# A change to a kernel

A Trainium2 kernel in raw Bass. Each change is traced through the code before it is run; then its result is given, and at the end why.

## The inputs

From the reference program:

~~~python
D_MODEL = 1024
BATCH = 1
SEQ = 256
DEPTH = 2
GRID_W = 64
CTX_LEN = 256
N_HEADS = 16
QK_NOPE = 64
QK_ROPE = 32
ROPE_FREQS = QK_ROPE // 4
V_HEAD = 64
Q_LORA = 256
KV_LORA = 128
ROPE_THETA = 10000.0
ATTN_DIM = N_HEADS * V_HEAD
SM_SCALE = (QK_NOPE + QK_ROPE) ** -0.5
Q_BLOCK = 128
F_GROUPS = 4
F_GROUP_DIM = 128
FOURIER_DIM = F_GROUPS * F_GROUP_DIM
OFF_KV = Q_LORA
OFF_KR = OFF_KV + KV_LORA
OFF_F = OFF_KR + QK_ROPE
OFF_G = OFF_F + FOURIER_DIM
IN_COLS = OFF_G + 2 * D_MODEL
D_FF = 2816
N_EXPERTS = 8
TOP_K = 2
D_FF_EXPERT = 3584
N_DENSE = (DEPTH + 1) // 2
N_MOE = DEPTH // 2
ALPHA = (2 * DEPTH) ** 0.25
BETA = (8 * DEPTH) ** -0.25
LN_EPS = 1e-6
RMS_EPS = 1e-6
kernel_name = "hybrid_mla_fnet_moe_diffusion_block"
_drawn_inputs = setup_inputs
def setup_inputs(seed: int = 0) -> dict:
    key = jax.random.key(seed)
    ks = jax.random.split(key, 32)
    def nrm(k, shape, scale):
        return jax.random.normal(k, shape, jnp.float32) * scale
    D = D_MODEL
    return {
        "x": nrm(ks[0], (BATCH, SEQ, D), 1.0),
        "c": nrm(ks[1], (BATCH, D), 1.0),
        "ctx": nrm(ks[2], (BATCH, CTX_LEN, D), 1.0),
        "c_ctx": nrm(ks[3], (D,), 1.0),
        "w_mod": nrm(ks[4], (DEPTH, D, 6 * D), 0.5 * D ** -0.5),
        "b_mod": nrm(ks[5], (DEPTH, 6 * D), 0.02),
        "w_in": nrm(ks[6], (DEPTH, D, IN_COLS), D ** -0.5),
        "g_q": 1.0 + nrm(ks[7], (DEPTH, Q_LORA), 0.02),
        "w_uq": nrm(ks[8], (DEPTH, Q_LORA, N_HEADS * (QK_NOPE + QK_ROPE)), Q_LORA ** -0.5),
        "g_kv": 1.0 + nrm(ks[9], (DEPTH, KV_LORA), 0.02),
        "w_uk": nrm(ks[10], (DEPTH, KV_LORA, N_HEADS * QK_NOPE), KV_LORA ** -0.5),
        "w_uv": nrm(ks[11], (DEPTH, KV_LORA, N_HEADS * V_HEAD), BETA * KV_LORA ** -0.5),
        "w_ao": nrm(ks[12], (DEPTH, ATTN_DIM, D), ATTN_DIM ** -0.5),
        "w_fo": nrm(ks[13], (DEPTH, FOURIER_DIM, D), BETA * FOURIER_DIM ** -0.5),
        "w_out": nrm(ks[14], (DEPTH, D, D), BETA * D ** -0.5),
        "ln1_g": 1.0 + nrm(ks[15], (DEPTH, D), 0.02),
        "ln1_b": nrm(ks[16], (DEPTH, D), 0.02),
        "ln2_g": 1.0 + nrm(ks[17], (DEPTH, D), 0.02),
        "ln2_b": nrm(ks[18], (DEPTH, D), 0.02),
        "w_ff_gate": nrm(ks[19], (N_DENSE, D, D_FF), D ** -0.5),
        "w_ff_up": nrm(ks[20], (N_DENSE, D, D_FF), BETA * D ** -0.5),
        "w_ff_down": nrm(ks[21], (N_DENSE, D_FF, D), BETA * D_FF ** -0.5),
        "w_router": nrm(ks[22], (N_MOE, D, N_EXPERTS), D ** -0.5),
        "b_router": nrm(ks[23], (N_MOE, N_EXPERTS), 0.01),
        "w_e_gate": nrm(ks[24], (N_MOE, N_EXPERTS, D, D_FF_EXPERT), D ** -0.5),
        "w_e_up": nrm(ks[25], (N_MOE, N_EXPERTS, D, D_FF_EXPERT), BETA * D ** -0.5),
        "w_e_down": nrm(ks[26], (N_MOE, N_EXPERTS, D_FF_EXPERT, D), BETA * D_FF_EXPERT ** -0.5),
    }
def setup_inputs(seed=0):
    import zlib
    import numpy as np
    out = dict(_drawn_inputs(seed))
    spreads = {}
    factors = {'ctx': 8.0,
     'c_ctx': 8.0,
     'b_mod': 8.0,
     'g_q': 8.0,
     'w_uq': 8.0,
     'g_kv': 8.0,
     'w_uk': 8.0,
     'w_uv': 6.343,
     'w_ao': 6.248,
     'b_router': 57.254}
    for name, (base, spread) in spreads.items():
        noise = np.random.default_rng([zlib.crc32(name.encode()), seed]).standard_normal(out[name].shape)
        drawn = base * np.exp(spread * noise) if base else spread * noise
        out[name] = __import__('jax').numpy.asarray(drawn.astype(out[name].dtype))
    for name, factor in factors.items():
        out[name] = (out[name] * factor).astype(out[name].dtype)
    return out
~~~

## The kernel

This version passes the check below. Parts that the changes do not touch are left out, as marked.

~~~python
from contextlib import ExitStack
import numpy as np
import concourse.bass as bass
from concourse import mybir
ALU = mybir.AluOpType
ACT = mybir.ActivationFunctionType
AX = mybir.AxisListType
F32 = mybir.dt.float32
F32R = mybir.dt.float32r
I32 = mybir.dt.int32
U32 = mybir.dt.uint32
P = 128
D = 1024
KD = D // P
# ... lines 15 to 18 left out
DEPTH = 2
HEADS = 16
NOPE = 64
ROPE = 32
QK = NOPE + ROPE
VH = 64
# ... lines 25 to 31 left out
OFF_G = OFF_F + FG * FC
# ... lines 33 to 35 left out
D_FE = 3584
# ... lines 37 to 44 left out
NFC = D_FE // 512
JOB_CHUNKS = 6 * NFC
E_SLOTS = SLOTS + 2
assert JOB_CHUNKS % E_SLOTS == 0 and JOB_CHUNKS % HIS == 0
LIGHT = {"h": P // 2, "q": P // 4}
HALVES = {c: P // m for c, m in LIGHT.items()}
SECOND = P // 2
HEAVY = P + SECOND
# ... lines 53 to 65 left out
S_GQ = S_C + 2 * KD
S_GKV = S_GQ + 2 * DEPTH
# ... lines 68 to 95 left out
BLOCKS = {True: block_order("hhqhqhqhqhhqqq"), False: block_order("q" * NFC)}
def expert_plan(two):
    after = [[] for _ in range(JOB_CHUNKS)]
    amid = [[] for _ in range(JOB_CHUNKS)]
    def put(t, *steps):
        after[t].extend(steps)
    def light(c, b, gate, up, down):
        put(gate, ("lgate", c, b))
        put(up, ("lup", c, b))
        amid[down].append(("lturn", c, b))
        put(down, ("ldown", c, b))
# ... lines 107 to 114 stand in the diff
    put(8, ("turn_sel",))
    put(9, ("turn_lsel", first))
    if two:
        put(10, ("turn_lsel", "q"))
    for i, (c, b) in enumerate(BLOCKS[two]):
        if two:
            at = 3 * i + (i < NFC)
            light(c, b, at, at + 1, at + 2)
        else:
            light(c, b, 6 * b + 1, 6 * b + 2, 6 * b + 4)
    if two:
        put(33, ("spread", "h", 0))
        amid[34].append(("spread", "h", 1))
        put(34, ("spread", "h", 2))
        amid[35].append(("spread", "h", 3))
    for fc in range(NFC):
        up = CHUNK_OF[("up", fc, 0)]
        put(up, ("sig", fc))
        if two:
            put(up + 1, ("sig2", fc))
        put(up + 2, ("act", fc))
    for fc in range(NFC):
        t = 6 * fc + 5 if fc < NFC - 1 else JOB_CHUNKS - 4
        put(t, ("turn", fc))
# ... lines 139 to 145 stand in the diff
        plan.append(("second", t))
        if t and ("low", t - 1) not in plan:
            plan.append(("low", t - 1))
        plan += amid[t]
        plan.append(("high", t))
        plan += after[t]
    return plan + [("low", JOB_CHUNKS - 1)]
def body_chunks(plan):
    chunks, freed = [], []
    for step in plan:
# ... lines 156 to 159 left out
        elif step[0] in ("lgate", "lup", "ldown"):
# ... lines 161 to 174 left out
def ring_chunks(w):
# ... lines 176 to 184 left out
    for l in range(DEPTH):
# ... lines 186 to 199 left out
        for u, (kind, jj) in enumerate(MERGE):
            src, k, c0 = {"ga": (w_in, KD, OFF_G), "gf": (w_in, KD, OFF_G + D), "ao": (w["w_ao"][l], KD, 0),
# ... lines 202 to 227 left out
def merged_plan(l):
# ... lines 229 to 238 left out
    for i in range(len(tiles) + 4):
# ... lines 240 to 249 left out
        g, at = divmod(i, per_group)
# ... lines 251 to 255 left out
def build(nc, w, out):
    ctx = ExitStack()
    with ctx:
        def sem(name):
            return ctx.enter_context(nc.semaphore(name))
# ... lines 261 to 276 left out
        reg_a = ctx.enter_context(nc.sbuf_tensor("reg_a", [P, 4096], F32))
# ... lines 278 to 280 left out
        lat_kv = ctx.enter_context(nc.sbuf_tensor("lat_kv", [P, NTOK], F32))
        at_lat = nc.sbuf_base - 4 * NTOK
        lat_q = ctx.enter_context(nc.sbuf_tensor("lat_q", [P, 2, NTOK], F32))
# ... lines 284 to 287 left out
        gate1 = ctx.enter_context(nc.sbuf_tensor("gate1", [P, 2, D], F32))
        gate2 = ctx.enter_context(nc.sbuf_tensor("gate2", [P, 2, D], F32))
        c_act = ctx.enter_context(nc.sbuf_tensor("c_act", [P, KD, 32], F32))
        modcol = ctx.enter_context(nc.sbuf_tensor("modcol", [P, DEPTH, 4, KD, 2], F32))
# ... lines 292 to 298 left out
        psum = ctx.enter_context(nc.psum_tensor("psum", [P, 8, 512], F32))
# ... lines 300 to 325 left out
        xn = reg_a[:, 2048:4096].rearrange("p (b n) -> p b n", b=2)
# ... lines 327 to 360 left out
        xg_mod = gate1[:, :, 0:512]
# ... lines 362 to 372 left out
        xn_of = [xn, reg_q[:, 10240:12288].rearrange("p (b n) -> p b n", b=2), xn_2, xn]
        at = [0]
        def part(n):
            at[0] += n
            return reg_q[:, at[0] - n:at[0]]
        e_sig, e_tmp, e_a = part(512), part(512), part(512)
        e_sig2, e_tmp2, e_a2 = part(256), part(256), part(256)
        l_sig, l_tmp, l_a = part(256), part(256), part(256)
        a2_t = part(4 * P).rearrange("p (b i n) -> p b i n", b=2, i=2)
        la_t = part(2 * P).rearrange("p (i n) -> p i n", i=2)
        x2 = part(KD * SECOND).rearrange("p (k n) -> p k n", k=KD)
# ... lines 384 to 391 stand in the diff
        at[0] = 8192
        gate_l = {"h": part(512), "q": part(256)}
        route_c = part(R_END)
# ... lines 395 to 401 left out
        rt = part(1460)
# ... lines 403 to 436 left out
        def job_counts(eng):
            eng.wait_ge(route_ready, 1)
            twos = eng.value_load(n_jobs_i[0:1, 0:1], min_val=1, max_val=3)
            ones = eng.value_load(n_jobs_i[0:1, 1:2], min_val=1, max_val=8)
            return twos, ones, eng.snap(twos + ones)
        def slot_at(at, top=NSLOT - 1):
            return nc.s_assert_within(at, 0, top, skip_runtime_bounds_check_because=
                                      "the loops' counts add up to fewer than NSLOT slots")
        def in_body(eng, two, g, twos):
            if two:
                return g * BODY[True], g * TURNS[True]
            return (eng.snap(g * BODY[False] + twos * (BODY[True] - BODY[False])),
# ... lines 449 to 454 stand in the diff
        slot_free = sem("slot_free")
        hi_ok = sem("hi_ok")
        lo_dve, lo_pool = sem("lo_dve"), sem("lo_pool")
# ... lines 458 to 496 left out
        fg_mm, fu_mm, fg_sig, fa_done = sem("fg_mm"), sem("fu_mm"), sem("fg_sig"), sem("fa_done")
        fd_mm = sem("fd_mm")
        r_mm, r_taken, route_ready = sem("r_mm"), sem("r_taken"), sem("route_ready")
# ... lines 500 to 506 stand in the diff
        at_mm, at_ok, at_lo_ok = sem("at_mm"), sem("at_ok"), sem("at_lo_ok")
        turn2_mm, a2t_ok = sem("turn2_mm"), sem("a2t_ok")
        st_mm, st_ok = sem("st_mm"), sem("st_ok")
        x_scaled, y_gated = sem("x_scaled"), sem("y_gated")
        y_zero, yhi_ok, y_dve, y2_ok = sem("y_zero"), sem("yhi_ok"), sem("y_dve"), sem("y2_ok")
# ... lines 512 to 518 stand in the diff
        l_st_mm, l_st_ok = of_light("l_st_mm"), of_light("l_st_ok")
        l_sc_mm, l_sc_ok = of_light("l_sc_mm"), of_light("l_sc_ok")
        chunks = ring_chunks(w)
        n_static = len(chunks)
        index_of = {name: n for n, (name, _) in enumerate(chunks)}
        arrive = []
        per_slot = [0] * max(RING.values())
        for n, (_, dmas) in enumerate(chunks):
            per_slot[n % SLOTS] += 16 * len(dmas)
            arrive.append(per_slot[n % SLOTS])
        is_split = [name[0] in SPLIT for name, _ in chunks]
# ... lines 530 to 566 left out
        def _(sp):
# ... lines 568 to 576 left out
            def load(n):
# ... lines 578 to 582 left out
                for c0, shape, src in chunks[n][1]:
                    sp.dma_start(slot_view(n, c0, shape), src).then_inc(landed[n % SLOTS], 16)
# ... lines 585 to 599 left out
            def pair_body(two, g, twos, total):
                base, _ = in_body(sp, two, g, twos)
                at = {"e": g, **{c: slot_at(light_at(two, c, g, twos, total)) for c in (("h", "q") if two else ("q",))}}
# ... lines 603 to 620 left out
            twos, ones, total = job_counts(sp)
# ... lines 622 to 630 left out
        def _(pe):
            pending = []
            def mm(o, lhs, rhs, start, stop, sig=None, free=None, **kw):
                ins = pe.matmul(o, lhs, rhs, start=start, stop=stop, **kw)
                if free is not None:
                    pending.append(free)
                if sig is not None:
                    ins.then_inc(sig, 1)
                elif pending:
                    ins.then_inc(pending.pop(0), 1)
                return ins
# ... lines 642 to 690 left out
            def turn_first(t):
# ... lines 692 to 695 left out
                for half in range(2):
# ... lines 697 to 699 left out
                    ins.then_inc(xn_turned[half], 1)
            def turn_tiles(use):
                _, _, tiles = ln_uses[use]
                for i, t in enumerate(tiles):
                    n = tiles_before[use] + i
                    pe.wait_ge(xn_ready, n + 1)
                    for half in range(2):
# ... lines 707 to 712 left out
                        ins.then_inc(xn_turned[half], 1)
# ... lines 714 to 775 left out
            def attention(l):
# ... lines 777 to 780 left out
                def fill(g, i):
# ... lines 782 to 796 left out
                    elif i in (1, 2):
                        c0 = 4 * ROPE + (i - 1) * P
# ... lines 799 to 801 left out
                    elif i in (3, 5):
                        c0 = 0 if i == 3 else P
# ... lines 804 to 813 left out
                def score(c):
                    u, g, h, _, s, qt = tiles[c]
# ... lines 816 to 834 left out
                def pv(u):
# ... lines 836 to 840 left out
                    for k in range(nt):
                        for h in range(2):
                            c0 = (2 * pair + h) * VH
# ... lines 844 to 855 left out
            def merge(l):
# ... lines 857 to 859 left out
                for u, (kind, jj) in enumerate(MERGE):
# ... lines 861 to 866 left out
                    for i in range(2):
# ... lines 868 to 872 left out
                        for k in range(kn):
# ... lines 874 to 877 left out
                            elif kind == "ao":
                                part = (k >= 4) + (k >= 7)
# ... lines 880 to 890 left out
            def output_projection(l):
                pe.wait_ge(mod_done, mod_at[(l, 11)] + 1)
                for dh in range(2):
                    for kk in range(2):
# ... lines 895 to 898 left out
                        for i, t in enumerate(range(t0[l], TT)):
                            cols = slice(t * P, (t + 1) * P)
# ... lines 901 to 906 left out
            def dense_mixer():
# ... lines 908 to 924 left out
                for dh in range(2):
                    for i, (fg, n) in enumerate(DOWN):
# ... lines 927 to 933 left out
                        for f, t in order:
                            pe.wait_ge(as_hi, dh * FT + f + 1)
                            pe.wait_ge(as_lo, dh * FT + f + 1)
                            cols = slice(t * P, (t + 1) * P)
# ... lines 938 to 941 left out
            def router():
# ... lines 943 to 949 left out
                mm(psum[:, 2, 0:NE], tri, taken[:, 0, :], start=True, stop=True)
                mm(psum[:, 3, 0:NE], one.to_broadcast([P, P]), taken[:, 0, :], start=True, stop=False)
                mm(psum[:, 3, 0:NE], tri, taken[:, 1, :], start=False, stop=True)
# ... lines 953 to 970 stand in the diff
                rows = slice(dh * SECOND, (dh + 1) * SECOND)
                mm(psum[:, bank, :], sel_slot[:, t, :], y_hi[:, cols], start=True, stop=False)
                mm(psum[:, bank, :], sel_slot[:, t, :], y_lo[:, cols], start=False, stop=not two,
# ... lines 974 to 976 left out
            def spread(c, n, banks):
                t, dh = divmod(n, 2)
                m = LIGHT[c]
                for i, bank in enumerate(banks):
                    at = len(banks) * dh + i
# ... lines 982 to 984 left out
            def pair_body(two, g, twos, total):
                base, turns = in_body(pe, two, g, twos)
                j42, j7 = g * JOB_CHUNKS, g * NFC
# ... lines 988 to 995 left out
                def second(t):
                    kind, fc, h = JOB_ORDER[t]
                    slot = arrived_at("e", t)
                    if kind == "gate" and h == 0:
# ... lines 1000 to 1006 stand in the diff
                        pe.wait_ge(a2t_ok, j7 + (fc + 1))
                        v = e_slot[slot].rearrange("p (f n) -> p f n", f=2)
                        for f in range(2):
                            side, i = divmod(2 * h + f, 2)
                            for dh in range(2):
                                end = f == 1 and dh == 1
                                mm(psum[dh * SECOND:(dh + 1) * SECOND, 6, :],
                                   a2_t[:, fc % 2, i, side * SECOND:(side + 1) * SECOND],
                                   v[:, f, dh * 512:(dh + 1) * 512], start=(fc == 0 and h == 0 and f == 0),
                                   stop=(fc == NFC - 1 and h == 1 and f == 1), sig=second_mm if end else None,
# ... lines 1017 to 1019 left out
                    c0 = 0 if kind == "gate" else 256
# ... lines 1021 to 1038 left out
                def high(t):
                    kind, fc, h = JOB_ORDER[t]
                    if h == 0:
                        if kind == "down":
                            pe.wait_ge(at_ok, j7 + (fc + 1))
                            pe.wait_ge(at_lo_ok, j7 + (fc + 1))
# ... lines 1045 to 1047 left out
                        elif fc:
                            pe.wait_ge(e_tmp_ok if kind == "gate" else a_ok, j7 + fc)
# ... lines 1050 to 1067 left out
                def light(c, kind, b):
                    m = LIGHT[c]
                    tiles = HALVES[c]
                    wide = 512 // tiles
                    for h in range(2):
                        slot = arrived_at(c, CHUNK_OF[(kind, b, h)])
                        if kind == "down":
                            v = e_slot[slot].rearrange("p (f n) -> p f n", f=2)
                            per = wide // P
                            cols = D // tiles
# ... lines 1078 to 1085 left out
                        else:
                            v = e_slot[slot].rearrange("p (k n) -> p k n", k=4)
                            c0 = 0 if kind == "gate" else wide
                            for k in range(4):
                                for i in range(tiles):
                                    end = k == 3 and i == tiles - 1
                                    mm(psum[i * m:(i + 1) * m, 7, c0:c0 + wide], x_l[c][:, 4 * h + k, :],
                                       v[:, k, i * wide:(i + 1) * wide], start=(h == 0 and k == 0),
                                       stop=(h == 1 and k == 3), sig=w_used if end else None, skip_group_check=True)
                first = "h" if two else "q"
                for step in PLANS[two]:
# ... lines 1097 to 1099 left out
                            second(step[1])
                    elif op == "low":
                        low_part(step[1])
# ... lines 1103 to 1117 stand in the diff
                            pe.wait_ge(l_add_ok["q"], j7 + 1)
                            pe.wait_ge(l_st_ok["q"], g + 1)
                            pe.wait_ge(sc_ok, g * 4 + 3)
                        elif c == "q":
                            pe.wait_ge(l_sc_ok["q"], g * 4 + n)
                        elif n == 0:
                            pe.wait_ge(a2t_ok, j7 + 5)
                            pe.wait_ge(l_add_ok["h"], j7 + NFC)
# ... lines 1126 to 1145 left out
                    elif op == "turn_lsel":
# ... lines 1147 to 1149 left out
                        else:
                            pe.wait_ge(l_st_ok[first], g + 1)
                        for t in range(2):
                            ins = pe.transpose(psum[:, 3, t * P:(t + 1) * P], sel_tok_l[c][:, t, :], ident)
                        ins.then_inc(l_st_mm[c], 1)
                    elif op == "lgate":
                        _, c, b = step
                        i = BLOCKS[two].index((c, b))
                        if i:
                            c0, b0 = BLOCKS[two][i - 1]
                            pe.wait_ge(l_add_ok[c0], j7 + (b0 + 1 + (c0 == "q")))
# ... lines 1161 to 1167 stand in the diff
                        light(c, "up", b)
                    elif op == "lturn":
                        _, c, b = step
                        pe.wait_ge(l_a_ok[c], j7 + (b + 1))
# ... lines 1172 to 1174 left out
                    elif op == "ldown":
                        _, c, b = step
                        pe.wait_ge(l_at_ok[c], j7 + (b + 1))
                        light(c, "down", b)
                    elif op == "turn":
                        fc = step[1]
                        if fc == 0:
                            pe.wait_ge(l_x_ok["q"], g + 1)
# ... lines 1183 to 1186 left out
                        pe.wait_ge(a_ok, j7 + (fc + 1))
# ... lines 1188 to 1190 left out
                    elif op == "turn2":
                        fc = step[1]
                        pe.wait_ge(at_ok, j7 + (fc + 1))
                        pe.wait_ge(at_lo_ok, j7 + (fc + 1))
                        pe.wait_ge(a2_ok, j7 + (fc + 1))
                        for i in range(2):
                            ins = pe.transpose(psum[:, 3, i * P:(i + 1) * P], e_a2[:, i * P:(i + 1) * P], ident)
# ... lines 1198 to 1203 stand in the diff
            pe.wait_ge(c_ready, 1)
            turn_first(0)
            turn_first(1)
# ... lines 1207 to 1219 left out
                if l == 0:
                    dense_mixer()
                    turn_tiles(2)
# ... lines 1223 to 1231 stand in the diff
                pair_body(False, pe.snap(i + twos), twos, total)
# ... lines 1233 to 1239 stand in the diff
                    pe.wait_ge(y_dve, 2 * total + n + 1)
                scatter(n, (6, 7, 4, 5)[n], False)
                if n >= 2:
# ... lines 1243 to 1245 left out
        def _(act):
# ... lines 1247 to 1314 left out
            def modulate_first(half):
                act.wait_ge(mod_done, 2 * half + 2)
# ... lines 1317 to 1336 left out
            for l in range(DEPTH):
                a = q0[l]
                for i in range(3):
                    act.wait_ge(in_mm, 8 * l + i + 1)
                    if i < 2:
                        dst, gcol, c0 = lat_q[:, i, a:NTOK], S_GQ + 2 * l + i, a
                    else:
                        dst, gcol, c0 = lat_kv[:, :], S_GKV + l, 0
                    act.activation(dst, psum[:, i, c0:NTOK], ACT.Copy, scale=small[:, gcol:gcol + 1])
                    act.activation(squares[:, i, c0:NTOK], psum[:, i, c0:NTOK], ACT.Square).then_inc(in_act, 1)
# ... lines 1347 to 1394 left out
                def turned(c):
                    u, g, _, h, s, qt = tiles[c]
# ... lines 1397 to 1478 left out
            for c in LIGHT:
                m, wide = LIGHT[c], D // HALVES[c]
                for i in range(HALVES[c]):
                    ins = act.activation(gate_l[c][i * m:(i + 1) * m, :],
                                         gate2[i * m:(i + 1) * m, 1, i * wide:(i + 1) * wide], ACT.Copy)
# ... lines 1484 to 1499 stand in the diff
                act.activation(xg_hi[:, 0:4, :].rearrange("p k n -> p (k n)"), xg_mod[:, 0, :], ACT.Copy)\
                   .then_inc(xg_act, 1)
            def outputs_hi(i):
# ... lines 1503 to 1505 left out
            def pair_body(two, g):
                base, turns = in_body(act, two, g, twos)
                j42, j7 = g * JOB_CHUNKS, g * NFC
# ... lines 1509 to 1516 left out
                for step in PLANS[two]:
# ... lines 1518 to 1521 left out
                    elif op == "sig":
                        fc = step[1]
                        act.wait_ge(w_used, used(two, base, "e", "gate", fc))
                        if fc:
                            act.wait_ge(a_ok, j7 + fc)
                        act.activation(e_sig, psum[:, 0, :], ACT.Sigmoid).then_inc(e_sig_ok, 1)
                    elif op == "sig2":
                        fc = step[1]
                        act.wait_ge(second_mm, j42 + (CHUNK_OF[("up", fc, 1)] + 1))
                        if fc:
                            act.wait_ge(a2_ok, j7 + fc)
                        act.activation(e_sig2, psum[:, 2, 0:256], ACT.Sigmoid).then_inc(s2_ok, 1)
                    elif op == "turn":
                        fc = step[1]
                        act.wait_ge(at_mm, j7 + (fc + 1))
                        act.activation(at_hi[:, fc % 2, :, :].rearrange("p f n -> p (f n)"), psum[:, 3, :], ACT.Copy)\
                           .then_inc(at_ok, 1)
                    elif op == "turn2":
                        fc = step[1]
                        act.wait_ge(turn2_mm, j7 + (fc + 1))
                        act.activation(a2_t[:, fc % 2, :, :].rearrange("p i n -> p (i n)"), psum[:, 3, 0:2 * P], ACT.Copy)\
                           .then_inc(a2t_ok, 1)
                    elif op == "lup":
                        _, c, b = step
                        wide = 512 // HALVES[c]
                        act.wait_ge(w_used, used(two, base, c, "up", b))
                        act.activation(l_sig[:, 0:wide], psum[:, 7, 0:wide], ACT.Sigmoid).then_inc(l_sig_ok[c], 1)
                    elif op == "lturn":
                        _, c, b = step
                        n = 512 // HALVES[c] // P
                        act.wait_ge(l_turn_mm[c], j7 + (b + 1))
# ... lines 1553 to 1565 left out
        def _(dve):
# ... lines 1567 to 1571 left out
            def mod_take(b):
# ... lines 1573 to 1575 left out
                if cb in GATE_BLOCKS:
                    gate = gate1 if cb < 6 else gate2
                    c0 = (cb % 2) * 512
                    dve.tensor_copy(gate[:, 0, c0:c0 + 512], psum[:, 5, :])
                    dve.tensor_copy(gate[:, 1, c0:c0 + 512], psum[:, 6, :]).then_inc(mod_done, 1)
                else:
# ... lines 1582 to 1585 left out
                    dve.scalar_tensor_tensor(out=dst, in0=src, scalar=float(m % 2), in1=bias, op0=ALU.add,
                                             op1=ALU.add).then_inc(mod_done, 1)
# ... lines 1588 to 1603 left out
            def modulate(l, which, t, n):
                dve.wait_ge(xn_turned[1], n + 1)
                s, m = t // 2, 2 * (which - 1)
                if (l, which) == (0, 2):
                    cols = slice(t * P, (t + 1) * P)
# ... lines 1609 to 1617 left out
            def norm_b(use, t, n):
                _, _, tiles = ln_uses[use]
# ... lines 1620 to 1624 left out
            def residual(t, dh, y, gate):
                cols = slice(dh * 512, (dh + 1) * 512)
# ... lines 1627 to 1654 left out
            def modulate_first(half):
                dve.wait_ge(mod_done, 2 * half + 2)
# ... lines 1657 to 1675 left out
            for l in range(DEPTH):
# ... lines 1677 to 1691 left out
                dve.tensor_tensor(k_rope[64:96, :], rope_a[64:96, :], rope_b[64:96, :], ALU.add).then_inc(kr_sum, 1)
# ... lines 1693 to 1828 left out
            dve.memset(y_l["q"], 0.0).then_inc(l_add_ok["q"], 1)
# ... lines 1830 to 1834 left out
            dve.wait_ge(l_add_ok["q"], 1)
# ... lines 1836 to 1855 left out
            dve.tensor_tensor(taken[:, :, :], hot[:, :, 0, :], hot[:, :, 1, :], ALU.add).then_inc(r_taken, 1)
# ... lines 1857 to 1890 left out
            link(dve.tensor_scalar(place_j[:, :, NE:NJOB], place_j[:, :, 0:NE], -float(HEAVY), 0.0, ALU.add, ALU.max))
            for t in range(2):
                to_slots(job_at[:, 0, t, :], place_j[:, t, :])
            dve.tensor_scalar(job_at[:, 1, :, :], job_at[:, 0, :, :], -float(P + 1), None, ALU.add)
            link(dve.tensor_scalar(job_at[:, 0, :, :], job_at[:, 0, :, :], -1.0, None, ALU.add))
            twos, ones, total = job_counts(dve)
            def select(two, i):
                at = bass.ds(slot_at(i), 1)
                for t in range(2):
                    ins = dve.tensor_scalar(sel_tok[:, t, :], iota, job_at[:, 0, t, at], None, ALU.is_equal)
                if two:
# ... lines 1902 to 1914 stand in the diff
                dve.tensor_copy(hi[1], xg_mod[:, 1, :]).then_inc(xd_ok, 1)
                dve.wait_ge(xd_ok, i * 2 + 2)
                low(lo[1], xg_mod[:, 1, :], hi[1])
                dve.wait_ge(xg_act, i + 1)
                low(lo[0], xg_mod[:, 0, :], hi[0]).then_inc(xg_dve, 1)
            def weigh(n, src, at, done):
# ... lines 1921 to 1924 left out
                dve.scalar_tensor_tensor(out=acc, in0=src,
                                         scalar=job_w[:, t, bass.ds(slot_at(at, NSLOT), 1)],
                                         in1=acc, op0=ALU.mult, op1=ALU.add).then_inc(done, 1)
            def outputs_lo(base, i):
# ... lines 1929 to 1932 left out
                for dh in range(2):
                    dve.wait_ge(yhi_ok, 2 * i + (dh + 1))
                    cols = slice(dh * 512, (dh + 1) * 512)
                    low(y_lo[:, cols], psum[:, 4 + dh, :], y_hi[:, cols]).then_inc(y_dve, 1)
            def pair_body(two, g, i=None):
                base, _ = in_body(dve, two, g, twos)
                j42, j7 = g * JOB_CHUNKS, g * NFC
# ... lines 1940 to 1946 left out
                def light_select(c):
                    at = bass.ds(slot_at(light_at(two, c, g, twos, total)), 1)
                    for t in range(2):
                        ins = dve.tensor_scalar(sel_tok_l[c][:, t, :], iota_l[c], job_at[:, 0, t, at], None, ALU.is_equal)
                    ins.then_inc(l_sel[c], 1)
# ... lines 1952 to 1955 left out
                dve.tensor_tensor(y2, psum[:, 6, :], gate_l["h"], ALU.mult).then_inc(y2_ok, 1)
                for step in PLANS[two]:
                    op = step[0]
# ... lines 1959 to 1971 stand in the diff
                            dve.wait_ge(sc_ok, g * 4 + (n + 1))
                        dve.wait_ge(l_sc_mm[c], g * 4 + (n + 1))
                        weigh(n, psum[:, 5:7, 0:256] if c == "q" else psum[:, 3, :],
                              light_at(two, c, g, twos, total) + (c == "h"), l_sc_ok[c])
# ... lines 1976 to 1995 left out
                    elif op == "sig":
                        fc = step[1]
                        dve.wait_ge(e_sig_ok, j7 + (fc + 1))
                        dve.tensor_tensor(e_tmp, e_sig, psum[:, 0, :], ALU.mult).then_inc(e_tmp_ok, 1)
                    elif op == "sig2":
                        fc = step[1]
                        dve.wait_ge(s2_ok, j7 + (fc + 1))
                        dve.tensor_tensor(e_tmp2, e_sig2, psum[:, 2, 0:256], ALU.mult).then_inc(t2_ok, 1)
                        dve.wait_ge(t2_ok, j7 + (fc + 1))
                        if fc:
                            dve.wait_ge(turn2_mm, j7 + fc)
                        dve.tensor_tensor(e_a2, e_tmp2, psum[:, 2, 256:512], ALU.mult).then_inc(a2_ok, 1)
                    elif op == "act":
                        fc = step[1]
                        dve.wait_ge(e_tmp_ok, j7 + (fc + 1))
                        dve.wait_ge(w_used, used(two, base, "e", "up", fc))
                        if fc:
                            dve.wait_ge(at_mm, j7 + fc)
                        dve.tensor_tensor(e_a, e_tmp, psum[:, 1, :], ALU.mult).then_inc(a_ok, 1)
                    elif op == "turn":
                        fc = step[1]
                        dve.wait_ge(at_ok, j7 + (fc + 1))
                        low(at_lo[:, fc % 2, :, :].rearrange("p f n -> p (f n)"), psum[:, 3, :],
                            at_hi[:, fc % 2, :, :].rearrange("p f n -> p (f n)")).then_inc(at_lo_ok, 1)
                    elif op == "lup":
                        _, c, b = step
                        wide = 512 // HALVES[c]
                        dve.wait_ge(l_sig_ok[c], j7 + (b + 1))
                        dve.tensor_tensor(l_tmp[:, 0:wide], l_sig[:, 0:wide], psum[:, 7, 0:wide], ALU.mult)\
                            .then_inc(l_tmp_ok[c], 1)
                        dve.wait_ge(l_tmp_ok[c], j7 + (b + 1))
                        dve.tensor_tensor(l_a[:, 0:wide], l_tmp[:, 0:wide], psum[:, 7, wide:2 * wide], ALU.mult)\
                            .then_inc(l_a_ok[c], 1)
                    elif op == "ldown":
                        _, c, b = step
                        cols = D // HALVES[c]
                        dve.wait_ge(w_used, used(two, base, c, "down", b))
                        if b == 0:
                            ins = dve.tensor_copy(y_l[c], psum[:, 7, 0:cols])
                        else:
                            ins = dve.tensor_tensor(y_l[c], y_l[c], psum[:, 7, 0:cols], ALU.add)
                        if b == NFC - 1:
                            ins.then_inc(l_sum_ok[c], 1)
                            dve.wait_ge(l_sum_ok[c], g + 1)
# ... lines 2040 to 2050 stand in the diff
            with dve.Fori(0, ones) as i:
                pair_body(False, dve.snap(i + twos), i)
            outputs_lo(twos * JOB_CHUNKS + total * BODY[False], total)
            dve.wait_ge(ln_in, 32 * 4)
            for n in range(4):
# ... lines 2056 to 2059 left out
                at = 2 if n % 2 == 0 else 0
# ... lines 2061 to 2075 left out
                dve.scalar_tensor_tensor(out=src, in0=z_sb[:, t, :], scalar=ln_rstd[:, k % 4:k % 4 + 1],
                                         in1=ln_last[1], op0=ALU.mult, op1=ALU.add).then_inc(x_new, 1)
        @block.gpsimd
        def _(pool):
# ... lines 2080 to 2086 left out
            def weights_of(use, t, i):
# ... lines 2088 to 2094 left out
                pool.tensor_tensor(x_res[:, t, :], z_of[use][:, t % 2, :], ln_rows[:, 1, :], ALU.add).then_inc(x_new, 1)
            for l in range(DEPTH):
# ... lines 2097 to 2119 left out
                for u, (kind, jj) in enumerate(MERGE):
                    if kind == "fo":
                        pool.wait_ge(g_mul, 16 * l + 8 + 2 * jj + 2)
                        for m in (2 * jj, 2 * jj + 1):
                            pool.tensor_tensor(merged[:, m, a:NTOK], gates[:, m, a:NTOK], gates[:, KD + m, a:NTOK],
                                               ALU.add).then_inc(m_done, 1)
# ... lines 2126 to 2139 left out
            twos, ones, total = job_counts(pool)
            def lows(two, g):
                for t in range(JOB_CHUNKS):
                    slot = RING_AT[two][("e", t)] % RING[two]
                    pool.wait_ge(hi_ok, g * JOB_CHUNKS + (n_split + t + 1))
                    if two:
                        pool.wait_ge(second_mm, g * JOB_CHUNKS + (t + 1))
# ... lines 2147 to 2153 left out
def constants():
# ... lines 2155 to 2162 left out
    both = np.stack([np.cos(ang), -np.sin(ang)], 1) / np.sqrt(SEQ)
# ... lines 2164 to 2172 left out
    for m in range(P):
        first = m // nf % 2 == 0
# ... lines 2175 to 2189 left out
    both = np.stack([c_ctx, c[0]], -1).reshape(KD, P, 2).transpose(1, 0, 2).reshape(P, -1)
# ... lines 2191 to 2227 left out
~~~

## The check

Each version is built for the chip and then run in the instruction-level simulator with its race detector on. The run must end, and the outputs must be finite and agree with the reference within bounds. A version can fail by a data race, a semaphore race, a deadlock, NaN or inf, wrong values, a read of memory that it has not written, or a refusal by the build. The simulator fills memory that was never written with NaN and refuses most reads of bytes that still belong to an earlier tile.

## Change 1, to the kernel above

~~~diff
--- before.py
+++ after.py
@@ -107,8 +107,6 @@
     first = "h" if two else "q"
     put(0, ("gather", first))
     put(1, ("scatter", 0), ("scatter", 1), ("scatter", 2))
-    if two:
-        put(2, ("gather", "q"))
     put(3, ("scatter", 3))
     for n in range(4):
         put(n + 4 if two else 2 + n // 2, ("spread", "q", n))
@@ -139,7 +137,10 @@
         if two:
             put(t + 1, ("turn2", fc))
     put(30, ("select",))
-    put(JOB_CHUNKS - 3, ("next",))
+    if two:
+        amid[JOB_CHUNKS - 2].append(("next",))
+    else:
+        put(JOB_CHUNKS - 3, ("next",))
     put(JOB_CHUNKS - 2, ("taken",))
     plan = []
     for t in range(JOB_CHUNKS):
@@ -384,8 +385,9 @@
         y2 = part(512)
         y_l = {"h": part(512), "q": part(256)}
         x_l = {c: part(KD * m).rearrange("p (k n) -> p k n", k=KD) for c, m in LIGHT.items()}
-        sel_tok, sel_tok2 = (part(2 * P).rearrange("p (t n) -> p t n", t=2) for _ in range(2))
-        sel_tok_l = {c: part(2 * P).rearrange("p (t n) -> p t n", t=2) for c in LIGHT}
+        sel_heavy, sel_light = (part(4 * P).rearrange("p (t n) -> p t n", t=2) for _ in range(2))
+        sel_tok, sel_tok2 = sel_heavy[:, :, 0:P], sel_heavy[:, :, P:2 * P]
+        sel_tok_l = {"h": sel_light[:, :, 0:P], "q": sel_light[:, :, P:2 * P]}
         sel_slot2 = part(2 * P).rearrange("p (t n) -> p t n", t=2)
         sel_slot_l = {c: part(2 * P).rearrange("p (t n) -> p t n", t=2) for c in LIGHT}
         assert at[0] <= 8192
@@ -449,6 +451,16 @@
                     eng.snap(g * TURNS[False] + twos * (TURNS[True] - TURNS[False])))
         def used(two, base, c, kind, fc):
             return base + (n_split + FREED_AT[two][(c, CHUNK_OF[(kind, fc, 1)])] + 1)
+        def heavy_at(two, k, c0, n):
+            per, wide = (2, HEAVY) if two else (4, P)
+            at = k % per * wide + c0
+            return psum[:, k // per, at:at + n]
+        def few_at(two, k, c0, n):
+            if not two:
+                at = k * LIGHT["q"] + c0
+                return psum[:, 3, at:at + n]
+            at = k % 5 * (LIGHT["h"] + LIGHT["q"]) + c0
+            return psum[:, 3 if k < 5 else 7, at:at + n]
         def light_at(two, c, g, twos, total):
             return total + g if c == "h" else total + twos + g
         landed = [sem(f"landed{i}") for i in range(max(RING.values()))]
@@ -500,7 +512,7 @@
         r_diff, r_exp = sem("r_diff"), sem("r_exp")
         sel_ready = sem("sel_ready")
         xg_mm, xm_ok, xd_ok, xg_act, xg_dve = (sem(n) for n in ("xg_mm", "xm_ok", "xd_ok", "xg_act", "xg_dve"))
-        x2_mm, x2_ok = sem("x2_mm"), sem("x2_ok")
+        x2_act, x2_dve = sem("x2_act"), sem("x2_dve")
         second_mm, hi_used = sem("second_mm"), sem("hi_used")
         e_sig_ok, e_tmp_ok, a_ok = sem("e_sig_ok"), sem("e_tmp_ok"), sem("a_ok")
         s2_ok, t2_ok, a2_ok = sem("s2_ok"), sem("t2_ok"), sem("a2_ok")
@@ -512,7 +524,7 @@
         sc_mm, sc_ok = sem("sc_mm"), sem("sc_ok")
         def of_light(name):
             return {c: sem(f"{name}_{c}") for c in LIGHT}
-        l_sel, l_gather_mm, l_x_ok = of_light("l_sel"), of_light("l_gather_mm"), of_light("l_x_ok")
+        l_sel, l_gather_mm, l_x_ok = of_light("l_sel"), sem("l_gather_mm"), of_light("l_x_ok")
         l_sig_ok, l_tmp_ok, l_a_ok = of_light("l_sig_ok"), of_light("l_tmp_ok"), of_light("l_a_ok")
         l_turn_mm, l_at_ok = of_light("l_turn_mm"), of_light("l_at_ok")
         l_add_ok, l_sum_ok = of_light("l_add_ok"), of_light("l_sum_ok")
@@ -953,18 +965,11 @@
                 mm(psum[:, 4, 0:NE], one.to_broadcast([P, P]), taken[:, 0, :], start=True, stop=False)
                 mm(psum[:, 4, 0:NE], one.to_broadcast([P, P]), taken[:, 1, :], start=False, stop=True, sig=r_mm)
             def gather(two):
-                if two:
-                    for k in range(KD):
-                        for t in range(2):
-                            mm(psum[:, 2, k * SECOND:(k + 1) * SECOND], xn[:, t, k * P:(k + 1) * P],
-                               sel_tok2[:, t, 0:SECOND], start=(t == 0), stop=(t == 1),
-                               sig=x2_mm if k == KD - 1 and t == 1 else None)
-                for half in range(2):
-                    for k in range(4):
-                        d0 = (4 * half + k) * P
-                        for t in range(2):
-                            mm(psum[:, half, k * P:(k + 1) * P], xn[:, t, d0:d0 + P], sel_tok[:, t, :],
-                               start=(t == 0), stop=(t == 1), sig=xg_mm if half == 1 and k == 3 and t == 1 else None)
+                for k in range(KD):
+                    for t in range(2):
+                        mm(heavy_at(two, k, 0, HEAVY if two else P), xn[:, t, k * P:(k + 1) * P],
+                           sel_heavy[:, t, 0:HEAVY if two else P], start=(t == 0), stop=(t == 1),
+                           sig=xg_mm if k == KD - 1 and t == 1 else None)
             def scatter(n, bank, two):
                 t, dh = divmod(n, 2)
                 cols = slice(dh * 512, (dh + 1) * 512)
@@ -1000,7 +1005,8 @@
                         if fc:
                             pe.wait_ge(a2_ok, j7 + fc)
                         else:
-                            pe.wait_ge(x2_ok, g + 1)
+                            pe.wait_ge(x2_act, g + 1)
+                            pe.wait_ge(x2_dve, g + 1)
                     if kind == "down":
                         if fc == 0 and h == 0:
                             pe.wait_ge(l_sc_ok["q"], g * 4 + 4)
@@ -1103,15 +1109,16 @@
                     elif op == "high":
                         high(step[1])
                     elif op == "gather":
-                        c = step[1]
-                        m = LIGHT[c]
-                        pe.wait_ge(l_sel[c], g + 1)
-                        if c != first:
-                            pe.wait_ge(l_x_ok[first], g + 1)
+                        pe.wait_ge(l_sel["q"], g + 1)
+                        if two:
+                            pe.wait_ge(l_sel["h"], g + 1)
+                            pe.wait_ge(l_add_ok["q"], j7 + 1)
+                        n = LIGHT["q"] + (LIGHT["h"] if two else 0)
+                        c0 = P - LIGHT["h"] if two else P
                         for k in range(KD):
                             for t in range(2):
-                                mm(psum[:, 3, k * m:(k + 1) * m], xn[:, t, k * P:(k + 1) * P], sel_tok_l[c][:, t, 0:m],
-                                   start=(t == 0), stop=(t == 1), sig=l_gather_mm[c] if k == KD - 1 and t == 1 else None)
+                                mm(few_at(two, k, 0, n), xn[:, t, k * P:(k + 1) * P], sel_light[:, t, c0:c0 + n],
+                                   start=(t == 0), stop=(t == 1), sig=l_gather_mm if k == KD - 1 and t == 1 else None)
                     elif op == "spread":
                         _, c, n = step
                         if c == "q" and n == 0:
@@ -1161,7 +1168,9 @@
                         else:
                             pe.wait_ge(l_add_ok["q"], j7 + 1)
                         if b == 0:
-                            pe.wait_ge(l_x_ok[c], g + 1)
+                            pe.wait_ge(l_x_ok["q"], g + 1)
+                            if two:
+                                pe.wait_ge(l_x_ok["h"], g + 1)
                         light(c, "gate", b)
                     elif op == "lup":
                         _, c, b = step
@@ -1198,6 +1207,8 @@
                         ins.then_inc(turn2_mm, 1)
                     elif op == "next":
                         pe.wait_ge(sel_ready, g + 2)
+                        if two:
+                            pe.wait_ge(a2t_ok, j7 + NFC)
                         gather(two)
                 assert not pending
             pe.wait_ge(const_in, 16)
@@ -1223,9 +1234,9 @@
             router()
             twos, ones, total = job_counts(pe)
             pe.wait_ge(sel_ready, 1)
-            gather(True)
             for i in range(HIS):
                 mm(psum[:, 3, 0:NE], ident, ident[:, 0:NE], start=True, stop=True, sig=hi_used)
+            gather(True)
             with pe.Fori(0, twos) as g:
                 pair_body(True, g, twos, total)
             with pe.Fori(0, ones) as i:
@@ -1233,7 +1244,8 @@
             pe.wait_ge(st_ok, total + 1)
             pe.wait_ge(l_add_ok["q"], total * NFC + 1)
             pe.wait_ge(l_st_ok["q"], total + 1)
-            pe.wait_ge(x2_ok, twos + 1)
+            pe.wait_ge(x2_act, twos + 1)
+            pe.wait_ge(x2_dve, twos + 1)
             pe.wait_ge(y_zero, ones + 1)
             for n in range(4):
                 if n < 2:
@@ -1484,16 +1496,14 @@
             ins.then_inc(x_scaled, 1)
             twos, ones, total = job_counts(act)
             def gathered(two, i):
+                act.wait_ge(xg_mm, i + 1)
                 if two:
-                    act.wait_ge(x2_mm, i + 1)
-                    for k in range(KD):
-                        ins = act.activation(x2[:, k, :], psum[:, 2, k * SECOND:(k + 1) * SECOND], ACT.Identity,
+                    for k in range(4):
+                        ins = act.activation(x2[:, k, :], heavy_at(two, k, P, SECOND), ACT.Identity,
                                              bias=modcol[:, 1, 2, k, 1:2], scale=modcol[:, 1, 3, k, 1:2])
-                    ins.then_inc(x2_ok, 1)
-                act.wait_ge(xg_mm, i + 1)
+                    ins.then_inc(x2_act, 1)
                 for k in range(4):
-                    cols = slice(k * P, (k + 1) * P)
-                    ins = act.activation(xg_mod[:, 0, cols], psum[:, 0, cols], ACT.Identity,
+                    ins = act.activation(xg_mod[:, 0, k * P:(k + 1) * P], heavy_at(two, k, 0, P), ACT.Identity,
                                          bias=modcol[:, 1, 2, k, 1:2], scale=modcol[:, 1, 3, k, 1:2])
                 ins.then_inc(xm_ok, 1)
                 act.wait_ge(xm_ok, i + 1)
@@ -1902,13 +1912,17 @@
                     for t in range(2):
                         ins = dve.tensor_scalar(sel_tok2[:, t, :], iota_l["h"], job_at[:, 1, t, at], None, ALU.is_equal)
                 ins.then_inc(sel_ready, 1)
-            def gathered(i):
+            def gathered(two, i):
                 dve.wait_ge(xg_mm, i + 1)
-                for k in range(4):
-                    cols = slice(k * P, (k + 1) * P)
-                    ins = dve.tensor_scalar(xg_mod[:, 1, cols], psum[:, 1, cols], modcol[:, 1, 3, 4 + k, 1:2],
-                                            modcol[:, 1, 2, 4 + k, 1:2], ALU.mult, ALU.add)
+                for k in range(4, KD):
+                    ins = dve.tensor_scalar(xg_mod[:, 1, (k - 4) * P:(k - 3) * P], heavy_at(two, k, 0, P),
+                                            modcol[:, 1, 3, k, 1:2], modcol[:, 1, 2, k, 1:2], ALU.mult, ALU.add)
                 ins.then_inc(xd_ok, 1)
+                if two:
+                    for k in range(4, KD):
+                        ins = dve.tensor_scalar(x2[:, k, :], heavy_at(two, k, P, SECOND), modcol[:, 1, 3, k, 1:2],
+                                                modcol[:, 1, 2, k, 1:2], ALU.mult, ALU.add)
+                    ins.then_inc(x2_dve, 1)
                 dve.wait_ge(xd_ok, i * 2 + 1)
                 hi = [xg_hi[:, 4 * h:4 * h + 4, :].rearrange("p k n -> p (k n)") for h in range(2)]
                 lo = [xg_lo[:, 4 * h:4 * h + 4, :].rearrange("p k n -> p (k n)") for h in range(2)]
@@ -1959,13 +1973,13 @@
                     if op == "high":
                         split_lo_of(step[1])
                     elif op == "gather":
-                        c = step[1]
-                        m = LIGHT[c]
-                        dve.wait_ge(l_gather_mm[c], g + 1)
-                        for k in range(KD):
-                            ins = dve.tensor_scalar(x_l[c][:, k, :], psum[:, 3, k * m:(k + 1) * m], modcol[:, 1, 3, k, 1:2],
-                                                    modcol[:, 1, 2, k, 1:2], ALU.mult, ALU.add)
-                        ins.then_inc(l_x_ok[c], 1)
+                        dve.wait_ge(l_gather_mm, g + 1)
+                        for c in ("h", "q") if two else ("q",):
+                            for k in range(KD):
+                                ins = dve.tensor_scalar(x_l[c][:, k, :],
+                                                        few_at(two, k, LIGHT["h"] if two and c == "q" else 0, LIGHT[c]),
+                                                        modcol[:, 1, 3, k, 1:2], modcol[:, 1, 2, k, 1:2], ALU.mult, ALU.add)
+                            ins.then_inc(l_x_ok[c], 1)
                     elif op == "spread":
                         _, c, n = step
                         if c == "q":
@@ -2040,11 +2054,11 @@
                             ins = dve.tensor_tensor(y_l[c], y_l[c], gate_l[c], ALU.mult)
                         ins.then_inc(l_add_ok[c], 1)
                     elif op == "taken":
-                        gathered(g + 1)
+                        gathered(two, g + 1)
             select(True, 0)
             for t in range(2):
                 to_slots(job_w[:, t, 1:NSLOT + 1], comb_j[:, t, :])
-            gathered(0)
+            gathered(True, 0)
             dve.wait_ge(x_scaled, 2)
             with dve.Fori(0, twos) as g:
                 pair_body(True, g)
~~~

### Trace

1. The diff in order.
- expert_plan drops the separate `("gather","q")` at chunk 2. In the two-body, `next` moves from after[39] to amid[40].
- SBUF: `sel_heavy` holds sel_tok|sel_tok2, and `sel_light` holds h|q.
- `heavy_at` and `few_at` map gathers to PSUM: heavy to banks 0-3 (two) or 0-1 (single), light to banks 3 and 7 (two) or 3 (single).
- Semaphores: x2_mm/x2_ok become x2_act/x2_dve, and l_gather_mm becomes a single semaphore.
- PE: heavy gather, second's waits, light gather, lgate's waits, next's a2t_ok wait, the hi_used loop moved ahead of the first gather, and the tail waits.
- ACT and DVE: `gathered` splits x2 as k 0-3 and k 4-7. The DVE gather step fills both x_l tiles.

2. Space and shapes. part(4P) twice is 1024 elements; the old four part(2P) were also 1024, so the total is unchanged. Heavy, two: k=7 gives bank 3, at=192, width 192, ending at 384. Single: k=3 gives bank 0, 384..512. Light, two: k=4 gives bank 3, 384..480; k=7 gives bank 7, 192..288. Single: k=7 gives 224..256. Every output stays inside one bank.

3. Does the heavy selection line up? `sel_heavy[:, t, 0:192]` is sel_tok followed by sel_tok2[0:64]. Readers use c0=0 width 128, and c0=P width 64. These match the old operands.

4. The light slice starts at c0=64, so h now reads columns 64..127 of its selection where it formerly read 0..63. Are they the same? Both sel_tok2 and sel_tok_l["h"] compare against `iota_l["h"]` over all 128 columns. The second scatter takes `rows = slice(dh * SECOND, ...)` and the h output is laid out as two 64-row halves; both need the index to repeat modulo 64. Its definition is left out, but that use implies repetition. Each light_select writes all 128 columns before l_sel. The q part is columns 128..159 at offset 64 of each 96-wide group, which `few_at(..., LIGHT["h"], 32)` reads. In the single body c0=128, n=32, and only q is read.

5. First trip. The old order had the hi_used matmuls write bank 3 after the gather; now bank 3 holds heavy k=6,7. The loop now precedes `gather(True)`, and PE matmuls complete in program order. The router's bank 3 readers are on DVE ahead of sel_ready, which PE waits for. DVE and ACT wait xg_mm>=1, signalled by the last matmul (k=7, t=1).

6. `gathered(True, i)`: ACT reads k 0-3, banks 0-1; DVE reads k 4-7, banks 2-3. No bank is shared. x2 rows 0-3 come from ACT, with the increment on the fourth; rows 4-7 come from DVE, with the increment on the last. xd_ok still gains two per call, matching `i * 2 + 1` and `i * 2 + 2`. DVE scalar operands keep index k, and x2 takes k directly. The old x2 is overwritten only after xg_mm, which follows the PE's gate/up reads of it.

7. Body start, two, g=0: `second(0)` waits x2_act>=1 and x2_dve>=1. x2_dve follows all DVE heavy reads in banks 2 and 3, so writing bank 2 is ordered. It also orders the light gather at after[0], which writes bank 3. Banks 0 and 1 belong to ACT reads; the first-gate wait in high is partly left out, while xg_act follows those reads.

8. First single body after the two-bodies has no second, so who orders bank 3 against the DVE x2 reads of the last two-layout gather? Its light gather waits `l_sel["q"], g + 1`. That increment comes from light_select, which uses the current g. Its call is left out, but it sits in the new body's DVE stream, behind the previous `taken`; the DVE queue is strict FIFO, and gathered itself contains later waits on xd_ok. The reads therefore precede it.

9. Light gather into bank 7, g=0: l_add_ok["q"]>=1 comes from the memset. g=1: >=8, that is one plus seven q blocks of body 0; the last block in the order is q, so DVE's last bank 7 read is done. lgate (0), at after[1], now waits both l_x_ok before overwriting bank 7. The scatters stand between gather and lgate; do they use bank 7? Their body banks are left out. The old lgate followed them without an sc_ok wait before writing bank 7, which points away from it.

10. Bank 3 until the next use: `turn` fc=0 at after[5] waits l_x_ok["q"]. DVE now does h, then q, so q covers both. turn_sel (8) comes after that. l_gather_mm counts one per body and is waited at g+1. Dropping the old wait between two bank 3 gathers is closed because they are one gather now.

11. `next` in amid[40]: turn fc=6 is at after[38], turn2 at after[39]. turn2 waits at_ok, at_lo_ok and a2_ok at 7, so banks 0-2 and the first bank 3 contents are consumed; `pe.wait_ge(a2t_ok, j7 + NFC)` closes turn2's own contents in bank 3. sel_ready g+2 comes from select at 30. ACT reaches turn2 before taken at after[40], so no cycle forms.

12. Can a later PE write clobber bank 3 before DVE reads it? The last light block has gate 39, up 40, down 41. Its lturn is in amid[41], and on DVE lup precedes taken in after[40], so l_a_ok alone would not protect bank 3. The lturn destination is left out (three lines). Elsewhere lturn falls between turn (after[5]) and turn2 (after[6]); in bank 3 it would need at_ok/at_lo_ok waits, for which three lines holding loop, transpose and increment leave no room. Bank 7, already consumed when l_a_ok fires, fits. down uses banks 4, 5 and second down uses 6. Nothing printed touches bank 3.

13. Single body: `next` stays at after[39] and writes banks 0-1, which ACT and DVE read with the same `two`. Whether ACT's taken call passes two is left out; its signature already had it. Tail: x2_act and x2_dve total 1+twos, matching the `twos + 1` waits.

14. Weighing: no fault follows from the printed lines. The riskiest access is heavy data in bank 3 across the end of a two-body; it is closed at entry by a2t_ok and at exit by x2_dve in second(0) or l_sel. The residual doubt is the unseen lturn bank. The forecast is a pass.

Verdict before the run: it passes the check (chance of passing: 82 in 100).

### Result

The version passed the check. It also gave the right result on a Trainium2 chip.

## Why change 1 passed

A near version failed with a data race:

~~~text
PsumBankConflict: PSUM bank conflict (core 0): PE WRITE(psum) and the earlier DVE READ(psum) both use PSUM bank 2, partitions 0-31, and nothing orders them: the earlier instruction is DVE instruction #957 and engine PE is only synchronized with DVE instructions through #955.
[cut]
~~~

From that version to this one:

~~~diff
--- before.py
+++ after.py
@@ -1169,5 +1169,7 @@
                             pe.wait_ge(l_add_ok["q"], j7 + 1)
                         if b == 0:
-                            pe.wait_ge(l_x_ok[c], g + 1)
+                            pe.wait_ge(l_x_ok["q"], g + 1)
+                            if two:
+                                pe.wait_ge(l_x_ok["h"], g + 1)
                         light(c, "gate", b)
                     elif op == "lup":
@@ -1913,4 +1915,8 @@
             def gathered(two, i):
                 dve.wait_ge(xg_mm, i + 1)
+                for k in range(4, KD):
+                    ins = dve.tensor_scalar(xg_mod[:, 1, (k - 4) * P:(k - 3) * P], heavy_at(two, k, 0, P),
+                                            modcol[:, 1, 3, k, 1:2], modcol[:, 1, 2, k, 1:2], ALU.mult, ALU.add)
+                ins.then_inc(xd_ok, 1)
                 if two:
                     for k in range(4, KD):
@@ -1918,8 +1924,4 @@
                                                 modcol[:, 1, 2, k, 1:2], ALU.mult, ALU.add)
                     ins.then_inc(x2_dve, 1)
-                for k in range(4, KD):
-                    ins = dve.tensor_scalar(xg_mod[:, 1, (k - 4) * P:(k - 3) * P], heavy_at(two, k, 0, P),
-                                            modcol[:, 1, 3, k, 1:2], modcol[:, 1, 2, k, 1:2], ALU.mult, ALU.add)
-                ins.then_inc(xd_ok, 1)
                 dve.wait_ge(xd_ok, i * 2 + 1)
                 hi = [xg_hi[:, 4 * h:4 * h + 4, :].rearrange("p k n -> p (k n)") for h in range(2)]
~~~

The easiest place to break is PSUM bank 2. In the two-layout, `heavy_at` puts k 4 and 5 there, and DVE reads each twice: 128 columns for `xg_mod[:, 1, ...]` and 64 for `x2`. PE next overwrites bank 2 in `second(0)`, whose fc = 0 waits are `x2_act` and `x2_dve`.

In the passing version the four `xg_mod` reads come first, and `ins.then_inc(x2_dve, 1)` sits on the last `x2` read. DVE is strict FIFO by the Trainium skill, so the signal on its last heavy read covers all eight.

The near version put the `x2` loop and its increment first and the `xg_mod` loop after it. `x2_dve` then said nothing about the later reads of k 4 and 5. The message fits: PE is synchronized through DVE #955, likely the `x2` read of k = 7 that carries the increment, and #957 is then likely the `xg_mod` read of k = 5, the last in bank 2. The PE writer is not named; `second(0)` is likely.

The deciding rule, from the message and the skill's bank-collision rule, is that a PE write and a DVE read of one bank and quadrant need an order, whatever their columns. The near version on a chip: not run.

The trace in hindsight. The forecast was right. Step 7 decided it: "x2_dve follows all DVE heavy reads in banks 2 and 3" is the property the near version lacked, though the trace did not say that it depends on the order of the two loops.

Step 9 is false in "The scatters stand between gather and lgate": scatters 0 to 2 do, at chunk 1, but scatter 3 is put at chunk 3, after the first lgate.

Step 4 inferred the repeating `iota_l["h"]`; steps 7, 8, 9, 12 and 13 leaned on left-out lines (high's first waits, the light_select call, scatter banks, lturn's bank, ACT's call). The pass and the right chip result settle these doubts for the runs made.

To carry over. When a regrouped PSUM layout makes one engine read a bank for two consumers, check that the semaphore the next PE writer waits on covers the last of those reads, as an increment on that read or on a later compute instruction of that engine does, and not just the last read of the group that comes first.
